# A change to a kernel

A Trainium2 kernel in raw Bass. Each change is traced through the code before it is run; then its result is given, and at the end why.

## The inputs

From the reference program:

~~~python
D_MODEL = 1024
BATCH = 1
SEQ = 1024
DEPTH = 1
SSD_HEADS = 8
SSD_HEAD_DIM = 64
SSD_INNER = SSD_HEADS * SSD_HEAD_DIM
SSD_GROUPS = 2
SSD_STATE = 128
SSD_CONV = 4
SSD_CHUNK = 128
SSD_XBC = SSD_INNER + 2 * SSD_GROUPS * SSD_STATE
DT_MIN = 0.001
DT_MAX = 0.1
MLA_HEADS = 8
MLA_NOPE = 64
MLA_ROPE = 32
MLA_QK = MLA_NOPE + MLA_ROPE
MLA_V = 64
MLA_Q_RANK = 256
MLA_KV_RANK = 128
MLA_INNER = MLA_HEADS * MLA_V
ROPE_THETA = 10000.0
ATTN_BLOCK = 128
MAX_POS_OFFSET = 4096
D_MIX = SSD_INNER + MLA_INNER
IN_SPLITS = (SSD_INNER, SSD_XBC, SSD_HEADS, MLA_Q_RANK, MLA_KV_RANK, MLA_ROPE)
D_IN_PROJ = sum(IN_SPLITS)
MOE_GROUPS = 4
MOE_EXPERTS_PER_GROUP = 8
MOE_EXPERTS = MOE_GROUPS * MOE_EXPERTS_PER_GROUP
MOE_TOP_K = 2
MOE_FF = 256
N_MOD = 6
EPS = 1e-6
kernel_name = "hymba_ssd_mla_hmoe_block"
~~~

The reference program's inputs, by name, type and shape:

~~~text
x: float32 [1, 1024, 1024]
c: float32 [1, 1024]
positions: int32 [1, 1024]
ada_w: float32 [1, 1024, 6144]
ada_b: float32 [1, 6144]
pre_norm_mix: float32 [1, 1024]
post_norm_mix: float32 [1, 1024]
pre_norm_ffn: float32 [1, 1024]
post_norm_ffn: float32 [1, 1024]
w_in: float32 [1, 1024, 1960]
conv_w: float32 [1, 4, 1024]
conv_b: float32 [1, 1024]
dt_bias: float32 [1, 8]
a_log: float32 [1, 8]
d_skip: float32 [1, 8]
ssd_norm: float32 [1, 512]
q_norm: float32 [1, 256]
w_uq: float32 [1, 256, 8, 96]
kv_norm: float32 [1, 128]
w_ukv: float32 [1, 128, 8, 128]
mla_out_norm: float32 [1, 512]
w_out: float32 [1, 1024, 1024]
w_group_router: float32 [1, 1024, 4]
b_group_router: float32 [1, 4]
w_expert_router: float32 [1, 1024, 32]
b_expert_router: float32 [1, 4, 8]
w_gate: float32 [1, 32, 1024, 256]
w_up: float32 [1, 32, 1024, 256]
w_down: float32 [1, 32, 256, 1024]
~~~

## The kernel

This version passes the check below. Parts that the changes do not touch are left out, as marked.

~~~python
import math
from contextlib import ExitStack
import numpy as np
import concourse.bass as bass
from concourse import mybir
F32 = mybir.dt.float32
BF16 = mybir.dt.bfloat16
I32 = mybir.dt.int32
ALU = mybir.AluOpType
ACT = mybir.ActivationFunctionType
AX_X = mybir.AxisListType.X
P = 128
# ... lines 13 to 18 left out
def hybrid_block(nc, x, c, positions, ada_w, ada_b, pre_norm_mix, post_norm_mix, pre_norm_ffn,
# ... lines 20 to 23 left out
    NT = T // P
    KC = D // P
    H = dt_bias.shape[1]
    TAPS, CH = conv_w.shape[1:]
    NCT = CH // P
    IN_SSD = ssd_norm.shape[1]
    HD = IN_SSD // H
    NX = IN_SSD // P
    G = (CH - IN_SSD) // (2 * P)
# ... lines 33 to 40 left out
    REST = H + RQ + RKV + ROPE
# ... lines 42 to 50 left out
    with ctx:
# ... lines 52 to 61 left out
        tri = keep("tri", [P, P])
# ... lines 63 to 88 left out
        dt_raw = keep("dt_raw", [P, NT, H])
        assert at[0] - FRONT >= 4 * D
        dtb = keep("dtb", [P, H])
        a_row = keep("a_row", [P, H])
        dsk = keep("dsk", [P, H])
# ... lines 94 to 115 left out
        def place(name, off, shape, dt=F32):
            return nc.alloc_sbuf_tensor_at(name, shape, dt, offset=REGION + off)
        W_IN_B = KC * w_in.shape[2] * 4
        R_A = 0
# ... lines 120 to 122 left out
        R_U = R_Z + NT * IN_SSD * 4
        LAT = REST - H
        R_S = R_U + NT * LAT * 4
        R_END = R_S + 24576
        w_x = place("w_x", R_A, [P, KC, CH])
        w_z = place("w_z", R_A + KC * CH * 4, [P, KC, IN_SSD])
        w_rest = place("w_rest", R_A + KC * (CH + IN_SSD) * 4, [P, KC, REST])
        hT = place("hT", R_HT, [P, KC, T])
        xbc = place("xbc", R_X, [P, NCT, T + PAD])
        zs = place("zs", R_Z, [P, NT, IN_SSD])
        u2 = place("u2", R_U, [P, NT, LAT])
        x_in = [place(f"x_in{i}", R_Z + 4096 * i if i < 7 else R_S + 16384, [P, D]) for i in range(NT)]
        acc = place("acc", R_S, [P, 2 * D])
        NQ = 4
        KQ = KC // NQ
        mod_rows4 = [place(f"mod_rows4{q}", R_S + 512 * q, [P, P]) for q in range(NQ)]
        first_rows = place("first_rows", R_S + 2048, [3 * KC, P])
        FIRST_OFF = [R_X + 8192 * i for i in range(4)] + [R_A + KC * CH * 4 + 8192 * i for i in range(3)] + [R_S + 8192]
        ada_first = [place(f"ada_first{i}", o, [P, KC // 2, 2, D // NQ]) for i, o in enumerate(FIRST_OFF)]
        ada_later = [place(f"ada_later{i}", R_S + 8192 * (i + 1), [P, 2 * D]) for i in range(2)]
        conv_tmp = [place(f"conv_tmp{i}", R_S + 16384 + 4096 * i, [P, T]) for i in range(2)]
        junk = place("junk", R_END, [P, D])
        ada_row = place("ada_row", R_U, [1, 2 * D])
        uq_nope = place("uq_nope", R_S + 8192, [P, QC, MH, NOPE])
        uq_pe = place("uq_pe", R_S + 12288, [P, QC, MH, ROPE])
        uk_nope = place("uk_nope", R_S, [P, MH, NOPE])
        uv_w = place("uv_w", R_S + 2048, [P, MH, V])
        RKC = QC + 1
        qT = [place(f"qT{h}", R_A + 4096 * h, [P, T]) for h in range(MH)]
        kT = [place(f"kT{h}", R_A + 32768 + 4096 * h, [P, T]) for h in range(MH)]
        y_mla = place("y_mla", R_A + 65536, [P, NT, INNER])
        cT = place("cT", R_HT + 4 * T, [P, RKC, T])
        k_rep = place("k_rep", R_S + 4096, [P, NT, P // ROPE, ROPE])
        v_sb = [place(f"v_sb{t}", (R_A + 81920 + 2048 * t) if t < 6 else (R_END + 2048 * (t - 6)), [P, MH, V]) for t in range(NT)]
        c_n = place("c_n", R_HT + 4 * T * (RKC + 1), [P, RKC, T])
        k_pe = place("k_pe", R_S + 19456, [P, NT, ROPE])
        rope_t = [place(f"rope_t{i}", R_S + 20480 + 512 * i, [P, MH, HR]) for i in range(4)]
        q_pe = [place(f"q_pe{i}", R_S + 22528 + 1024 * i, [P, MH * ROPE]) for i in range(2)]
        probs = [place(f"probs{i}", R_S + 4096 * i, [P, T]) for i in range(2)]
        probsT = [place(f"probsT{i}", R_S + 8192 + 4096 * i, [P, T]) for i in range(4)]
        o_sb = [place(f"o_sb{i}", R_U + 2048 * i, [P, HALF]) for i in range(2)]
        NH = NT * H
        w_out_sb = place("w_out_sb", R_A, [P, KC, D])
        wide2 = lambda name, off, n=2: [place(f"{name}{i}", off + 2048 * i, [P, IN_SSD]) for i in range(n)]
        xd = wide2("xd", R_A + 32768)
# ... lines 168 to 173 stand in the diff
        b_tok = [place(f"b_tok{i}", R_A + 61440 + 1024 * i, [P, G * P]) for i in range(2)]
        cb = [place(f"cb{i}", R_A + 63488 + 1024 * i, [P, G, P]) for i in range(2)]
        SLIM = R_U + 8192
        slim = [place(f"slim{i}", SLIM + 256 * i, [P, NT, H]) for i in range(14)]
        dt_x, dt_abs, dt_e, dt_s, dt_z, dt_r, dt_m, dt_all, adt, acs, tot, dec_in, dec_out, dec_all = slim
        big = lambda name, off: place(name, off, [P, D])
        h2_T = place("h2_T", R_A + 81920, [P, KC, P])
        cat = big("cat", R_A + 86016)
        cat_T = [place(f"cat_T{i}", o, [P, KC, P]) for i, o in enumerate((R_A + 90112, R_S))]
        h2 = [big(f"h2_{i}", R_U + 4096 * i) for i in range(2)]
        x2 = [big(f"x2_{i}", R_S + 4096 * (i + 1)) for i in range(2)]
        y_sc = big("y_sc", R_S + 12288)
# ... lines 186 to 191 stand in the diff
        LANE = HT
        front = lambda name, off, shape: nc.alloc_sbuf_tensor_at(name, shape, F32, offset=FRONT + off)
        logits = front("logits", 0, [P, NT, NG + E])
        both = front("both", 1152, [P, NT, E])
        before = front("before", 2176, [P, NT, E])
        lm, cand = (front(f"lm{i}", 3200 + 128 * i, [P, E]) for i in range(2))
        g_max = front("top0", 3584, [P, NT])
        code = front("code", 3680, [P, 1])
        g_code, g_mask = (front(f"g_code{i}", 3712 + 32 * i, [P, NG]) for i in range(2))
        rev = front("rev", 3776, [P, E])
        rank, high, lane = (front(f"rank{i}", 3904 + 64 * i, [P, 2, NT]) for i in range(3))
        g_ex = front("g_ex", 4096, [P, NT, NG])
        g_sum, e2, den = (front(f"den{i}", 4224 + 32 * i, [P, NT]) for i in range(3))
        top8 = front("top8", 4320, [P, NT, 8])
        at8 = nc.alloc_sbuf_tensor_at("at8", [P, 8], mybir.dt.uint32, offset=FRONT + 4576)
        R_RT = R_A + 161792
        R_XG = R_RT + 16384
        lane_oh = place("lane_oh", R_S + 16384, [P, 2, NT, LANE])
        lane_v = place("lane_v", R_A + 24576, [P, 2, NT - 1, LANE])
        lane_last = place("lane_last", R_A + 86016, [P, 2, LANE])
        h2_diag = place("h2_diag", R_A + 86016 + 2 * LANE * 4, [P, P])
        picked = place("picked", R_S + 20480, [P, 2, NT, E])
        prod = place("prod", R_S + 22528, [P, 2, NT, E])
        half_oh = place("half_oh", R_S + 12288, [P, 2, NT, 2 * NTILE])
        late = lambda name, i, shape: place(name, R_S + 4096 + 128 * i, shape)
        n_half, base_t, near32, incl, upto, off_row, off_hit = (late(f"late{i}", i, [P, E])[:, :] for i in range(7))
        he_f, off_f = (late(f"he{i}", 7 + i, [P, 1])[:, :] for i in range(2))
        base_j, half_j = (late(f"base_j{i}", 9 + i, [P, 2, NT]) for i in range(2))
        put_f = place("put_f", R_S + 4096 + 128 * 11, [P, NTILE])
        put_i = put_f.bitcast(I32)
        SLOT_PARTS = ((0, 0, NT), (1, 0, NT // 2), (1, NT // 2, NT))
        assert 4 * T <= 2 ** 23 and T & (T - 1) == 0
        HID_BANK = (4, 7)
        assert FF == FC * P and FC == len(HID_BANK)
        W_OFF = [R_A + 32768, R_A + 57344, R_A + 112640, R_A + 88064, R_A, R_A + 137216]
        assert len(W_OFF) == RING and all(o % 32 == 0 for o in W_OFF) and E * 4 == 128
        UNIT = 8
        SLOT = (2 * KC + 4 * FC) * FF // UNIT
        ring = place("ring", R_A, [P, (R_END + 4096) // (4 * UNIT), UNIT])
# ... lines 231 to 233 left out
        x_g = [place(f"x_g{i}", R_XG + 4096 * i, [P, D]) for i in range(2)]
        xg_T = [nc.alloc_sbuf_tensor_at(f"xg_T{i}", [P, KC, P], F32, offset=SPENT + 4096 * i) for i in range(2)]
        y_e = [place(f"y_e{i}", R_A + 24576 + 4096 * i, [P, D]) for i in range(2)]
        near_gu = place("near_gu", R_RT, [P, 2, KC * FF])
        near_dn = [nc.alloc_sbuf_tensor_at(f"near_dn{i}", [P, D], F32, offset=o) for i, o in enumerate((SPENT + 8192, FRONT))]
        hid_s = [place(f"hid_s{i}", R_A + 81920 + 1024 * i, [P, FF]) for i in range(2)]
        hid = [place(f"hid{i}", R_A + 83968 + 1024 * i, [P, FC, P]) for i in range(2)]
        hid_T = [place(f"hid_T{i}", R_A + 86016 + 1024 * i, [P, FC, P]) for i in range(2)]
        YG_OFF = [R_A + 8192 * i for i in range(NT)]
        YS_OFF = [R_A + 65536 + 4096 * i for i in range(4)] + [R_S + 4096 * i for i in range(4)]
        y_g = [place(f"y_g{i}", o, [P, 2, D]) for i, o in enumerate(YG_OFF)]
        y_sum = [place(f"y_sum{i}", o, [P, D]) for i, o in enumerate(YS_OFF)]
        PE_TILES = (1, 2, 3, 5, 6, 7)
        x2_all = place("x2_all", R_A + 88064, [P, NT, D])
        w_diag = place("w_diag", R_A + 120832, [P, 2 * len(PE_TILES), P])
        PS = ctx.enter_context(nc.psum_tensor("PS", [P, 8, HALF], F32))
        BANK = [PS[:, i, :] for i in range(8)]
        def on_pe(t):
            return sum(1 for v in PE_TILES if v < t)
        def pe_sum(t):
            n = PE_TILES.index(t) % 4 * 2
            return PS[:, n:n + 2, :].rearrange("p a n -> p (a n)")
        NAMES = """c_loaded small_loaded masks_made x_loaded0 x_loaded1 x_loaded2 x_loaded3 x_loaded4 x_loaded5 x_loaded6 x_loaded7
            win_x_loaded0 win_x_loaded1 win_x_loaded2 win_x_loaded3 win_rest_loaded ada_loaded0 ada_loaded1 hs_dve win_hi_loaded
            first_loaded0 first_loaded1 first_loaded2 first_loaded3 first_loaded4 first_loaded5 first_loaded6 first_loaded7
            first_copied first_turned first_small ada_row_loaded rows_loaded c_ready ada_step acc_ready mod1_ready mod_rows_ready
            mod_summed sq_done rstd_done xn_done xT_done hT_act hT_dve unit_done unit_act unit_dve z_done z_read
            rest_done rest_read conv_done conv_silu consts_T consts_read angle_done trig_done c_sq_done
            w_up_loaded kpe_step kpe_spread cn_done cT_done cT_read rope_step kn_done kn_act kn_dve qn_done qn_act qn_dve
            kpeT_done kpe_act kpe_dve kpe_copied pad_zeroed qpe_done qpeT_done qpe_act qpe_dve v_done v_read
            qk_done max_done exp_done pT_done pT_dve pT_act pv_done inv_done o_copied oT_done o_read dt_pos dt_exp a_exp adt_done cums_done cums_read cums_exp ssd_xT ssd_cb ssd_rows
            ssd_diag ssd_off ssd_state ssd_cbm ssd_arg ssd_xd ssd_xsk ssd_m ssd_y1 ssd_prev ssd_b ssd_exp
            ssd_xds ssd_prevd ssd_y ssd_offr fold_pool fold_pe fold_dve w_out_loaded ssd_ysum y_sq_done cat_done catT_done catT_act catT_dve yo_done
            yo_sq y_out x_res_loaded0 x_res_loaded1 x2_done x2_sq h2_half h2_done h2_stored0 h2_stored1 h2T_done
            h2T_act h2T_dve lg_done lg_read w_r_loaded rt_both w_loaded0 w_loaded1 w_loaded2 w_loaded3 w_loaded4 w_loaded5 pool_step dve_step""".split()
        S = {n: sem(n) for n in NAMES}
        LATE = """tx_done tx_act tx_dve gu_done silu_done hid_done th_done th_read dn_done ye_act ye_dve ye_stored0
# ... lines 271 to 277 stand in the diff
            hT_dve unit_done unit_act unit_dve z_done z_read rest_done rest_read conv_done conv_silu consts_T
            consts_read kpe_step kpe_spread cn_done cT_done cT_read rope_step kn_done kn_act kn_dve qn_done qn_act qn_dve
            kpeT_done kpe_act kpe_dve kpe_copied pad_zeroed qpe_done qpeT_done qpe_act qpe_dve v_done v_read w_up_loaded trig_done c_sq_done angle_done
            x_loaded2 x_loaded3 x_loaded4 x_loaded5 x_loaded6 x_loaded7 win_x_loaded1 win_x_loaded2 win_x_loaded3 qk_done max_done exp_done
            pT_done pT_dve pT_act pv_done oT_done""".split()
        S.update({new: S[old] for new, old in zip(LATE, EARLY, strict=False)})
        assert len(LATE) <= len(EARLY)
        block_in = nc.Block()
        block = block_in.__enter__()
        ROW0 = 2 * D
        PARTS = ada_w.shape[2] // ROW0
        ada_v = ada_w[0].rearrange("(p k) n -> p k n", k=KC)
        first_v = ada_w[0][:, 0:ROW0].rearrange("(p k) (s q f) -> p k s q f", k=KC, s=2, q=NQ)
        win_v = w_in[0].rearrange("(k p) n -> p k n", p=P)
        XC0, XC1 = IN_SSD, IN_SSD + CH
        col = lambda v: v[0].rearrange("(p k) -> p k", k=v.shape[1] // P)
        rows = lambda v, n=P: v.partition_broadcast(n)
        def ada_place(n):
            return ada_later[n % 2], n % 2, (n - KC) // 2 + 1
        SMALL = 12
        FIRST = HALF // P
        B1 = modc
        PAIRS = MH // 2
        UNITS = PAIRS * NT * 2
        QUAD = NT // 2
        GROUPS = UNITS // (2 * QUAD)
        QPE = MH * ROPE
        def unit(g):
            return g // (2 * NT), NT - 1 - g % (2 * NT) // 2, g % 2
        def wide_units(n):
            return sum(1 for g in range(n) if unit(g)[1] >= QUAD)
        def pe_rows(h):
            return slice(NOPE, QK) if h % 2 == 0 else slice(ROPE, NOPE)
        def nope_rows(h):
            return slice(h % 2 * NOPE, (h % 2 + 1) * NOPE)
        def depth(h):
            return QK if h % 2 == 0 else P
# ... lines 315 to 376 left out
        def _(pool):
            def link(ins):
                pool_steps[0] += 1
                ins.then_inc(S["pool_step"], 1)
                pool.wait_ge(S["pool_step"], pool_steps[0])
# ... lines 382 to 392 left out
            pool.affine_select(out=tri[:, :], in_=ones[:, :], pattern=[[1, P]], compare_op=ALU.is_ge,
# ... lines 394 to 404 left out
            for t_, v_ in ((G1, post_norm_mix), (A2, pre_norm_ffn), (G2, post_norm_ffn)):
                pool.dma_start(t_[:, :], rows(v_[0])).then_inc(S["rows_loaded"], 16)
# ... lines 407 to 422 left out
            link(pool.tensor_tensor(f(dt_x), dt_raw[:, :, :], dtb[:, :].unsqueeze(1).to_broadcast([P, NT, H]), ALU.add))
# ... lines 424 to 440 left out
            link(pool.tensor_tensor(f(adt), f(dt_all), a_row[:, :].unsqueeze(1).to_broadcast([P, NT, H]), ALU.mult))
# ... lines 442 to 459 left out
        def _(act):
# ... lines 461 to 496 left out
            act.dma_start(dtb[:, :], rows(dt_bias[0])).then_inc(S["small_loaded"], 16)
            act.dma_start(a_row[:, :], rows(a_log[0])).then_inc(S["small_loaded"], 16)
            act.dma_start(dsk[:, :], rows(d_skip[0])).then_inc(S["small_loaded"], 16)
            act.dma_start(qn_col[:, :], col(q_norm)).then_inc(S["small_loaded"], 16)
            act.dma_start(kvn_col[:, :], col(kv_norm)).then_inc(S["small_loaded"], 16)
            act.dma_start(rb_row[:, 0:NG], rows(b_group_router[0])).then_inc(S["small_loaded"], 16)
            act.dma_start(rb_row[:, NG:], rows(b_expert_router[0].rearrange("g e -> (g e)"))).then_inc(S["small_loaded"], 16)
# ... lines 504 to 523 left out
            for t in range(NT):
# ... lines 525 to 527 left out
                act.activation(zs[:, t, :], BANK[t % 2][:, 0:IN_SSD], ACT.Silu).then_inc(S["z_read"], 1)
# ... lines 529 to 591 left out
        def _(dve):
# ... lines 593 to 597 left out
            def link(ins):
                dve.wait_ge(S["dve_step"], mark(ins))
# ... lines 600 to 686 left out
            def mod_rows(part):
                dve.wait_ge(S["rows_loaded"], 48)
                first, second = ((G1, B2), (A2, G2))[part - 1]
                for q in range(4):
# ... lines 691 to 695 left out
                    elif part == 2 and q < 2:
# ... lines 697 to 739 left out
            for t in range(NT):
                dve.wait_ge(S["rest_done"], t + 1)
                dve.tensor_copy(dt_raw[:, t, :], BANK[6 + t % 2][:, 0:H])
                dve.tensor_copy(u2[:, t, :], BANK[6 + t % 2][:, H:REST]).then_inc(S["rest_read"], 1)
# ... lines 744 to 826 left out
        def _(pe):
# ... lines 828 to 876 left out
            def unit_part(n, k0, k1):
# ... lines 878 to 880 left out
                elif n == 4:
# ... lines 882 to 889 left out
            for q in range(NQ):
                for n in range(4):
                    unit_part(n, q * KQ, (q + 1) * KQ)
                    if q < NQ - 1:
# ... lines 894 to 896 left out
                        elif n == 2:
                            first_turn(q + 1)
                    elif n < 2:
# ... lines 900 to 916 left out
            def latent_T(t):
# ... lines 918 to 920 left out
                elif t >= 2:
# ... lines 922 to 926 left out
            for t in range(NT):
                if t >= 2:
                    pe.wait_ge(S["z_read"], t - 1)
                elif t == 0:
                    pe.wait_ge(S["consts_read"], 1)
                for k in range(KC):
                    last = pe.matmul(BANK[t % 2][:, 0:IN_SSD], hT[:, k, t * P:(t + 1) * P], w_z[:, k, :],
# ... lines 934 to 937 left out
                elif t == 0:
# ... lines 939 to 1065 left out
        HG = H // G
# ... lines 1067 to 1076 left out
        def load_gate_up(eng, e, r):
            load_gate(eng, e, r)
            load_up(eng, e, r)
        def load_expert(eng, e, r):
            load_gate_up(eng, e, r)
            load_down(eng, e, r)
        EB = NG
        ROUND = float(2 ** 23)
        FAR = 1.5 * ROUND
        STEPS = 23
        def gather(pool, n):
            pool.indirect_dma_start(x_g[n % 2][:, :], None, h2_rows,
                                    bass.IndirectOffsetOnAxis(ap=idx_i[:, n:n + 1], axis=0),
                                    bounds_check=T - 1, oob_is_err=False).then_inc(S[f"xg_loaded{n % 2}"], 16)
        def steps(eng, run):
            eng.wait_ge(S["pairs_made"], 1)
            n_steps = eng.snap(eng.value_load(free_i[0:1, E - 1:E], min_val=1, max_val=NTILE))
            run(0, STEPS)
            with eng.If(n_steps > STEPS):
                run(STEPS, NTILE)
        def slot_of(eng, m):
            a = eng.value_load(pair_i[m:m + 1, 0:1], min_val=0, max_val=max(W_OFF) // (4 * UNIT))
            return ring[:, bass.ds(a, SLOT), :].rearrange("p a b -> p (a b)")
        def tile(t):
            return 0 <= t < NT
        def out_bank(t):
            return 0 if t == NT - 1 else 6
        with nc.Block() as block:
            @block.sync
            def _(sp):
                def load_x(t):
                    if t >= 2:
                        sp.wait_ge(S["h2_half"], t - 1)
                        sp.wait_ge(S["h2T_done"], t - 1)
                        sp.wait_ge(S[f"x2_stored{t % 2}"], 16 * (t // 2))
                    sp.dma_start(x2[t % 2][:, :], x[0, t * P:(t + 1) * P, :]).then_inc(S[f"x_res_loaded{t % 2}"], 16)
# ... lines 1113 to 1121 stand in the diff
                        sp.wait_ge(S["cat_done"], NT)
                        load_down(sp, 1, 1)
                    sp.wait_ge(S["h2_done"], t + 1)
                    sp.dma_start(h2_rows[t * P:(t + 1) * P, :], h2[t % 2][:, :]).then_inc(S[f"h2_stored{t % 2}"], 16)
                    if t + 2 < NT:
                        load_x(t + 2)
                    if t == NT - 4:
                        sp.wait_ge(S["ssd_off"], NT - 1)
                        sp.wait_ge(S["ssd_m"], 2 * NT)
                        sp.wait_ge(S["cat_done"], 5)
                        load_expert(sp, 2, 2)
                        load_up(sp, 3, 3)
                        load_down(sp, 3, 3)
                        load_gate_up(sp, 1, 1)
                    if t == NT - 2:
                        sp.wait_ge(S["catT_done"], NT)
                        sp.wait_ge(S["yo_done"], NT - 1)
                        load_gate(sp, 3, 3)
                        sp.wait_ge(S["yo_done"], NT)
                        load_expert(sp, 4, 4)
                sp.wait_ge(S["h2_stored0"], 16 * NT // 2)
                load_gate(sp, 5, 5)
                sp.wait_ge(S["lg_done"], NT)
                load_down(sp, 5, 5)
                def landed(e):
                    for part in "wud":
                        sp.wait_ge(S[f"{part}_loaded{e % RING}"], 16 * (e // RING + 1))
                        sp.sem_inc(S[f"{part}_ready"], 1)
                def last_step(e):
                    return sp.value_load(free_i[0:1, e:e + 1], min_val=1, max_val=NTILE)
                for e in range(RING - 2):
                    landed(e)
                sp.wait_ge(S["h2_stored1"], 16 * NT // 2)
                sp.wait_ge(S["xg_loaded0"], 16)
                sp.wait_ge(S["xg_loaded1"], 16)
                load_up(sp, 5, 5)
# ... lines 1158 to 1195 left out
            def _(pool):
# ... lines 1197 to 1200 left out
                def decayed(ch):
# ... lines 1202 to 1204 left out
                    pool.tensor_tensor(heads(xds[ch % 2][:, :]), heads(xd[ch % 2][:, :]), by_head(dec_out[:, ch, :], HD),
                                       ALU.mult).then_inc(S["ssd_xds"], 1)
# ... lines 1207 to 1225 left out
                        inverse_root(pool, 3, t + 2, S["y_sq_done"], 2 * (t + 3), 2, "rstd_y")
                    if tile(t):
                        inverse_root(pool, 6, t, S["x2_sq"], t + 1, 1, "rstd_x2")
                    if 0 < t + 3 < NT - 1:
                        carried(t + 3)
                for u in range(2):
                    pool.wait_ge(S[f"h2_stored{u}"], 16 * NT // 2)
                pool.wait_ge(S["idx_read"], 1)
                gather(pool, 0)
                gather(pool, 1)
                def scatter(n):
                    b = n % 2
                    if n == 0:
                        pool.wait_ge(S["dst_read"], 1)
                    pool.wait_ge(S["ye_act"], n + 1)
                    pool.wait_ge(S["ye_dve"], n + 1)
                    pool.indirect_dma_start(y_rows, bass.IndirectOffsetOnAxis(ap=dst_i[:, n:n + 1], axis=0),
                                            y_e[b][:, :], None,
                                            bounds_check=2 * T - 1, oob_is_err=False).then_inc(S[f"ye_stored{b}"], 16)
                def run(lo, hi):
                    for n in range(lo, hi):
                        if n >= 2:
                            pool.wait_ge(S["tx_done"], n - 1)
                            gather(pool, n)
                        if n >= lo + 3:
                            scatter(n - 3)
                    for n in range(hi - 3, hi):
                        scatter(n)
                    for b in range(2):
                        pool.wait_ge(S[f"ye_stored{b}"], 16 * len(range(b, hi, 2)))
                steps(pool, run)
                for t in range(NT):
                    inverse_root(pool, 7, t, S["ysum_sq"], t + 1)
            @block.tensor
            def _(pe):
                adt_f = adt[:, :, :].rearrange("p t h -> p (t h)")
# ... lines 1262 to 1267 stand in the diff
                    for _ in range(n):
                        pe.matmul(BANK[bank][:, 0:P], ident[:, :], ones[:, :], start=True, stop=True)
# ... lines 1270 to 1275 stand in the diff
                        h = g * HG + j
                        last = pe.matmul(BANK[2][:, j * P:(j + 1) * P], adt[:, ch, h:h + 1].to_broadcast([P, P]),
                                         tri[:, :], start=True, stop=True)
                    last.then_inc(S["ssd_rows"], 1)
                def turned(ch):
                    if ch:
                        pe.wait_ge(S["ssd_prev"], ch)
                    for j in range(NX):
                        last = pe.transpose(BANK[0][:, j * P:(j + 1) * P], chan(j, ch), ident[:, :])
                    last.then_inc(S["ssd_xT"], 1)
                    if ch:
                        pe.wait_ge(S["ssd_b"], ch)
                        pe.wait_ge(S["ssd_cbm"], ch)
                    for g in range(G):
                        pe.transpose(BANK[1][:, g * P:(g + 1) * P], chan(NX + g, ch), ident[:, :])
                    for g in range(G):
                        last = pe.matmul(BANK[1][:, (G + g) * P:(G + g + 1) * P], chan(NX + g, ch), chan(NX + G + g, ch),
                                         start=True, stop=True)
                    last.then_inc(S["ssd_cb"], 1)
                def states(ch):
                    if ch:
                        pe.wait_ge(S["ssd_prev"], ch)
                        pe.wait_ge(S["ssd_y1"], ch)
                        for g in range(G):
                            last = pe.matmul(BANK[3][:, g * GC:(g + 1) * GC], chan(NX + G + g, ch),
                                             state[:, g * GC:(g + 1) * GC], start=True, stop=True)
                        last.then_inc(S["ssd_off"], 1)
                    if ch < NT - 1:
                        pe.wait_ge(S["ssd_b"], ch + 1)
                        pe.wait_ge(S["ssd_xsk"], ch + 1)
                        pe.wait_ge(S["ssd_xds"], ch + 1)
                        for g in range(G):
                            last = pe.matmul(BANK[0][:, g * GC:(g + 1) * GC], b_tok[ch % 2][:, g * P:(g + 1) * P],
                                             xds[ch % 2][:, g * GC:(g + 1) * GC], start=True, stop=True)
                        last.then_inc(S["ssd_state"], 1)
                def diagonal(ch):
                    pe.wait_ge(S["ssd_xd"], ch + 1)
                    if ch:
                        pe.wait_ge(S["ssd_offr"], ch)
                    for h in range(H):
                        if h % HG == 0:
                            pe.wait_ge(S["ssd_m"], 2 * ch + h // HG + 1)
                        last = pe.matmul(BANK[3][:, h * HD:(h + 1) * HD],
                                         decay[ch % 2 * 2 + h // HG][:, h % HG * P:(h % HG + 1) * P],
                                         xd[ch % 2][:, h * HD:(h + 1) * HD], start=True, stop=True)
                    last.then_inc(S["ssd_diag"], 1)
                def cat_T_of(t):
# ... lines 1323 to 1328 stand in the diff
                    if t >= 3:
                        pe.wait_ge(S["lg_read"], t - 2)
                    for k in range(KC):
                        last = pe.transpose(BANK[4 + k // 4][:, k % 4 * P:(k % 4 + 1) * P], cat[:, k::KC], ident[:, :])
                    last.then_inc(S["catT_done"], 1)
                def project(t, m0, m1):
                    for m in range(m0, m1):
                        j, k = m // KC, m % KC
                        if m == 0:
                            pe.wait_ge(S["catT_act"], t + 1)
                            pe.wait_ge(S["catT_dve"], t + 1)
                            if t == NT - 1:
                                pe.wait_ge(S["ssd_xsk"], NT)
                                pe.wait_ge(S["ssd_b"], NT)
                                pe.wait_ge(S["ssd_cbm"], NT)
                            elif t:
                                pe.wait_ge(S["y_out"], t)
                            else:
                                pe.wait_ge(S["cums_read"], 2)
                        last = pe.matmul(BANK[out_bank(t) + j], cat_T[t % 2][:, k, :],
                                         w_out_sb[:, k, j * HALF:(j + 1) * HALF], start=(k == 0), stop=(k == KC - 1))
                        if m == 2 * KC - 1:
                            last.then_inc(S["yo_done"], 1)
                def h2_T_of(t):
                    pe.wait_ge(S["x2_done"], t + 1)
                    pe.wait_ge(S["catT_act"], min(t + 3, NT))
                    pe.wait_ge(S["catT_dve"], min(t + 3, NT))
                    if t:
                        pe.wait_ge(S["lg_read"], t)
                    for k in range(KC):
                        last = pe.transpose(BANK[4 + k // 4][:, k % 4 * P:(k % 4 + 1) * P], x2[t % 2][:, k::KC], ident[:, :])
                        if k == KC // 2 - 1:
                            last.then_inc(S["x2T_half"], 1)
                    last.then_inc(S["h2T_done"], 1)
                def route(t):
                    pe.wait_ge(S["h2T_dve"], t + 1)
# ... lines 1365 to 1369 left out
                for t in range(-3, NT):
# ... lines 1371 to 1391 left out
                    if t == -3:
                        pe.wait_ge(S["cums_read"], 2)
# ... lines 1394 to 1422 left out
                pe.wait_ge(S["h2_scaled"], 1)
                for j in range(D // HALF):
                    last = pe.matmul(BANK[6 + j], h2_diag[:, :], y_sc[:, j * HALF:(j + 1) * HALF], start=False, stop=True)
                last.then_inc(S["h2_sum"], 1)
# ... lines 1427 to 1430 left out
                pe.matmul(BANK[2][:, 0:E], ones[:, :], both[:, NT - 1, :], start=False, stop=True).then_inc(S["counts_done"], 1)
                pe.matmul(BANK[3][:, 0:E], tri_lt[:, :], both[:, NT - 1, :], start=False, stop=True).then_inc(S["ranks_done"], 1)
                busy(5, 14)
                pe.wait_ge(S["h2_done"], NT)
                for i, (j, t0, t1) in enumerate(SLOT_PARTS):
                    pe.wait_ge(S["slots_done"], i + 1)
                    pe.wait_ge(S["lanes_scaled"], j + 1)
# ... lines 1438 to 1440 left out
                last.then_inc(S["idx_done"], 1)
# ... lines 1442 to 1525 left out
            def _(act):
                act.wait_ge(S["cums_read"], 3)
# ... lines 1528 to 1535 left out
                def exp_of(ch, g):
                    act.wait_ge(S["ssd_arg"], 2 * ch + g + 1)
                    d = decay[ch % 2 * 2 + g][:, :]
                    act.activation(d, d, ACT.Exp).then_inc(S["ssd_exp"], 1)
                def y_squares(t):
                    if t >= 2:
                        act.wait_ge(S["yo_sq"], t - 1)
                    elif t:
# ... lines 1544 to 1548 left out
                    act.activation(junk[:, 0:IN_SSD], zs[:, t, :], ACT.Square, scale=IN_SSD ** -0.5,
# ... lines 1550 to 1596 left out
                for j in range(2):
                    act.wait_ge(S["lanes_made"], j + 1)
                    for t in range(NT - 1):
                        last = act.activation(lane_v[:, j, t, :], lane_oh[:, j, t, :], ACT.Copy, scale=v_tab[:, j, t:t + 1])
                    last.then_inc(S["lanes_scaled"], 1)
                    if j == 0:
                        act.wait_ge(S["h2_sum"], 1)
                        act.wait_ge(S["h2_stored1"], 16 * (NT // 2 - 1))
                        act.activation(h2[1][:, :], PS[:, 6:8, :].rearrange("p a n -> p (a n)"), ACT.Copy).then_inc(S["h2_done"], 1)
                act.wait_ge(S["route_act"], 1)
                act.activation(g_ex[:, :, :], g_ex[:, :, :], ACT.Exp).then_inc(S["router_exp"], 1)
                act.wait_ge(S["route_act"], 2)
                act.activation(e2[:, :], e2[:, :], ACT.Exp).then_inc(S["router_exp"], 1)
# ... lines 1610 to 1631 left out
                def nearer(n, w, need):
# ... lines 1633 to 1638 left out
                    act.wait_ge(S["u_ready"], need)
                    act.sem_inc(S["u_here"], 1)
                def nearer_down(n, w, need):
                    act.wait_ge(S["d_ready"], need)
                    act.sem_inc(S["d_here"], 1)
# ... lines 1644 to 1653 left out
                    for n in range(lo, hi):
                        if n + 1 < hi:
                            src = source(n + 1)
                        silu(n)
                        if n + 1 < hi:
                            tx(n + 1)
                            nearer(n + 1, *src)
                        y_of(n)
                        if n + 1 < hi:
                            nearer_down(n + 1, *src)
                steps(act, run)
                def scaled(t):
                    act.wait_ge(S[f"yg_loaded{t}"], 16)
                    act.activation(y_sum[t][:, :], y_g[t][:, 0, :], ACT.Copy, scale=wts[:, 0, t:t + 1])\
                        .then_inc(S["ya_scaled"], 1)
                scaled(0)
                for t in range(NT):
                    if t + 1 < NT and t + 1 not in PE_TILES:
                        scaled(t + 1)
                    if t in PE_TILES:
                        act.wait_ge(S["ysum_pe"], PE_TILES.index(t) + 1)
                    else:
                        act.wait_ge(S["ysum_done"], t + 1 - on_pe(t))
                    if t:
                        act.wait_ge(S["ysum_sq"], t)
                    act.activation(junk[:, :], pe_sum(t) if t in PE_TILES else y_sum[t][:, :], ACT.Square, scale=D ** -0.5,
                                   accum_out=stat[:, 7, t:t + 1]).then_inc(S["ysum_sq"], 1)
            @block.vector
            def _(dve):
                def link(ins):
                    step_dve[0] += 1
                    ins.then_inc(S["dve_step"], 1)
                    dve.wait_ge(S["dve_step"], step_dve[0])
                dve.wait_ge(S["cums_done"], 1)
                flat = lambda t: t[:, :, :].rearrange("p t h -> p (t h)")
                heads = lambda v: v.rearrange("p (h d) -> p h d", d=HD)
                dve.tensor_copy(flat(acs), BANK[6][:, 0:NH]).then_inc(S["cums_read"], 1)
# ... lines 1691 to 1696 stand in the diff
                    dve.wait_ge(S["ssd_xT"], ch + 1)
                    if ch >= 2:
                        dve.wait_ge(S["ssd_diag"], ch - 1)
                        dve.wait_ge(S["ssd_xds"], ch - 1)
                    dve.tensor_tensor(heads(xd[ch % 2][:, :]), heads(BANK[0]), by_head(dt_all[:, ch, :], HD), ALU.mult)\
                        .then_inc(S["ssd_xd"], 1)
                def xsk_of(ch):
                    if ch >= 2:
                        dve.wait_ge(S["ssd_ysum"], ch - 1)
                    dve.tensor_tensor(heads(xsk[ch % 2][:, :]), heads(BANK[0]), by_head(dsk[:, :], HD), ALU.mult)\
                        .then_inc(S["ssd_xsk"], 1)
                def cb_of(ch):
                    dve.wait_ge(S["ssd_b"], ch + 1)
                    dve.tensor_tensor(cb[ch % 2][:, :, :], BANK[1][:, G * P:2 * G * P].rearrange("p (g l) -> p g l", g=G),
# ... lines 1711 to 1718 stand in the diff
                    if g == 0:
                        dve.wait_ge(S["ssd_cbm"], ch + 1)
                    d = decay[ch % 2 * 2 + g][:, :].rearrange("p (h l) -> p h l", l=P)
                    dve.wait_ge(S["ssd_exp"], 2 * ch + g + 1)
                    dve.tensor_tensor(d, d, cb[ch % 2][:, g:g + 1, :].to_broadcast([P, HG, P]), ALU.mult)\
                        .then_inc(S["ssd_m"], 1)
                def y_off(ch):
                    if ch == 1:
                        dve.wait_ge(S["cums_exp"], 1)
                    if ch >= 2:
                        dve.wait_ge(S["ssd_y"], ch - 1)
                    dve.wait_ge(S["ssd_off"], ch)
                    dve.tensor_tensor(heads(y_part[ch % 2][:, :]), heads(BANK[3]), by_head(dec_in[:, ch, :], HD), ALU.mult)\
                        .then_inc(S["ssd_offr"], 1)
                def state_of(ch):
                    dve.wait_ge(S["ssd_state"], ch + 1)
                    if ch:
                        dve.wait_ge(S["ssd_prevd"], ch)
                        dve.wait_ge(S["ssd_off"], ch)
                        ins = dve.tensor_tensor(state[:, :], BANK[0], state_d[:, :], ALU.add)
                    else:
                        ins = dve.tensor_copy(state[:, :], BANK[0])
                    ins.then_inc(S["ssd_prev"], 1)
                def y_diag(ch):
                    y = y_part[ch % 2][:, :]
                    dve.wait_ge(S["ssd_diag"], ch + 1)
                    if ch:
                        dve.wait_ge(S["ssd_offr"], ch)
                        ins = dve.tensor_tensor(y, BANK[3], y, ALU.add)
                    else:
                        ins = dve.tensor_copy(y, BANK[3])
                    ins.then_inc(S["ssd_y1"], 1)
                def joined(t):
                    dve.wait_ge(S["rstd_y"], t + 1)
                    if t:
                        dve.wait_ge(S["catT_done"], t)
                    dve.tensor_scalar(cat[:, 0:IN_SSD], zs[:, t, :], rstd[:, 3, t:t + 1], None, ALU.mult)
                    dve.tensor_scalar(cat[:, IN_SSD:], y_mla[:, t, :], rstd[:, 4, t:t + 1], None, ALU.mult)\
# ... lines 1757 to 1782 left out
                def h2T_half(t):
                    dve.wait_ge(S["x2T_half"], t + 1)
# ... lines 1785 to 1825 left out
                def lanes(j):
                    dve.tensor_tensor(lane_oh[:, j, 0:EARLY_T, :], iota_row[:, 0:LANE].unsqueeze(1).to_broadcast([P, EARLY_T, LANE]),
                                           lane[:, j, 0:EARLY_T].unsqueeze(2).to_broadcast([P, EARLY_T, LANE]), ALU.is_equal)\
                        .then_inc(S["lanes_made"], 1)
# ... lines 1830 to 1898 left out
                dve.tensor_scalar(h2_diag[:, :], ident[:, :], rstd[:, 6, NT - 1:NT], None, ALU.mult).then_inc(S["h2_scaled"], 1)
# ... lines 1900 to 1906 left out
                dve.wait_ge(S["counts_done"], 1)
                halves = mark(dve.tensor_scalar(n_half, BANK[2][:, 0:E], 1.0, 1.0 / HT, ALU.max, ALU.mult))
                dve.wait_ge(S["ranks_done"], 1)
# ... lines 1910 to 1933 left out
                for j, t0, t1 in SLOT_PARTS:
                    dve.tensor_tensor(half_oh[:, j, t0:t1, :], iota_row[:, 0:2 * NTILE].unsqueeze(1).to_broadcast([P, t1 - t0, 2 * NTILE]),
                                      half_j[:, j, t0:t1].unsqueeze(2).to_broadcast([P, t1 - t0, 2 * NTILE]), ALU.is_equal)\
                        .then_inc(S["slots_done"], 1)
                dve.wait_ge(S["idx_done"], 1)
# ... lines 1939 to 1941 left out
                dve.tensor_scalar(idx_i[:, :], put_i[:, :], 1, 2 * T - 1, ALU.logical_shift_right, ALU.bitwise_and).then_inc(S["idx_read"], 1)
                dve.tensor_scalar(dst_i[:, :], put_i[:, :], 4 * T - 1, None, ALU.bitwise_and).then_inc(S["dst_read"], 1)
                dve.tensor_tensor(g_ex[:, :, :], logits[:, :, 0:NG], wide(g_max, NG), ALU.subtract).then_inc(S["route_act"], 1)
                dve.tensor_tensor(e2[:, :], top8[:, :, 1], top8[:, :, 0], ALU.subtract).then_inc(S["route_act"], 1)
# ... lines 1946 to 1960 left out
                dve.wait_ge(S["router_exp"], 2)
# ... lines 1962 to 1993 left out
                def nearer(n, w):
                    dve.wait_ge(S["u_here"], n + 1)
# ... lines 1996 to 1998 left out
                def nearer_down(n, w):
                    dve.wait_ge(S["d_here"], n + 1)
# ... lines 2001 to 2048 left out
def kernel(**inputs):
# ... lines 2050 to 2055 left out
    for name in _INS:
        a = _np.ascontiguousarray(inputs[name])
        arrays[f"in_{name}_dram"] = a
        args.append(nc.dram_tensor(f"in_{name}_dram", a.shape, _mybir.dt.from_np(a.dtype), kind="ExternalInput").ap())
    shape = inputs["x"].shape
    args.append(nc.dram_tensor("out_0_dram", shape, _mybir.dt.float32, kind="ExternalOutput").ap())
# ... lines 2062 to 2064 left out
~~~

## The check

Each version is built for the chip and then run in the instruction-level simulator with its race detector on. The run must end, and the outputs must be finite and agree with the reference within bounds. A version can fail by a data race, a semaphore race, a deadlock, NaN or inf, wrong values, a read of memory that it has not written, or a refusal by the build. The simulator fills memory that was never written with NaN and refuses most reads of bytes that still belong to an earlier tile.

## Change 1, to the kernel above

~~~diff
--- before.py
+++ after.py
@@ -168,6 +168,7 @@
         xds = wide2("xds", R_A + 36864)
         xsk = wide2("xsk", R_A + 40960)
         decay = wide2("decay", R_A + 45056, 4)
+        decay_pair = [place(f"decay_pair{i}", R_A + 45056 + 4096 * i, [P, 2 * IN_SSD]) for i in range(2)]
         y_part = wide2("y_part", R_A + 53248)
         state = wide2("state", R_A + 57344, 1)[0]
         state_d = wide2("state_d", R_A + 59392, 1)[0]
@@ -186,6 +187,9 @@
         h2_rows = nc.dram_tensor("h2_rows", [T, D], F32).ap()
         y_rows = nc.dram_tensor("y_rows", [2 * T, D], F32).ap()
         x2_rows = nc.dram_tensor("x2_rows", [T, D], F32).ap()
+        acs_rows = nc.dram_tensor("acs_rows", [NT, H * P], F32).ap()
+        acs_T = place("acs_T", SLIM, [NH, P])
+        PE_ROWS = 2
         w_r = place("w_r", SLIM + 14 * 256, [P, KC, NG + E])
         fold = place("fold", R_U + 4096, [P, KC, P])
         fold_r = place("fold_r", R_U + 4096, [P, KC, NG + E])
@@ -271,7 +275,7 @@
             ye_stored1 w_ready tx_half x2_stored0 x2_stored1 x2_back near_half near_gu_act near_gu_dve near_dn_act near_dn_dve pair_step pairs_made xg_loaded0 xg_loaded1 ya_scaled ysum_done ysum_sq o_scaled o_done o_stored yg_loaded0 yg_loaded1 yg_loaded2
             yg_loaded3 yg_loaded4 yg_loaded5 yg_loaded6 yg_loaded7 moe_stored w_diag ysum_pe
             rstd_y rstd_yo rstd_x2 rank_early rev_made gate_done u_loaded0 u_loaded1 u_loaded2 u_loaded3 u_loaded4 u_loaded5
-            d_loaded0 d_loaded1 d_loaded2 d_loaded3 d_loaded4 d_loaded5 u_ready d_ready u_here d_here router_exp route_act ranks_done slots_done idx_done idx_read dst_read lanes_made lanes_scaled x2T_half counts_done h2_scaled h2_sum""".split()
+            d_loaded0 d_loaded1 d_loaded2 d_loaded3 d_loaded4 d_loaded5 u_ready d_ready u_here d_here router_exp route_act ranks_done slots_done idx_done idx_read dst_read lanes_made lanes_scaled x2T_half counts_done h2_scaled h2_sum acs_out rows_here0 rows_here1""".split()
         EARLY = """x_loaded0 x_loaded1 win_x_loaded0 win_rest_loaded ada_loaded0 ada_loaded1 first_loaded2 ada_row_loaded
             first_loaded0 first_loaded1 first_loaded3 first_loaded4 first_loaded5 first_loaded6 first_loaded7 first_copied first_turned
             c_ready ada_step acc_ready mod1_ready mod_rows_ready mod_summed sq_done xn_done xT_done hT_act
@@ -1113,9 +1117,20 @@
                 sp.dma_start(w_out_sb[:, :, :], w_out[0].rearrange("(p k) n -> p k n", k=KC)).then_inc(S["w_out_loaded"], 16)
                 load_x(0)
                 load_x(1)
+                def spread_rows(ch):
+                    sp.wait_ge(S["ssd_diag"], ch - 1)
+                    sp.dma_start(decay_pair[ch % 2][:, :], rows(acs_rows[ch])).then_inc(S[f"rows_here{ch % 2}"], 16)
+                sp.wait_ge(S["cums_read"], 4)
+                sp.wait_ge(S["ssd_xds"], 1)
+                sp.dma_start(acs_rows.rearrange("c (h l) -> (c h) l", l=P), acs_T[:, :]).then_inc(S["acs_out"], 16)
+                sp.wait_ge(S["acs_out"], 16)
+                spread_rows(2)
+                spread_rows(3)
                 for t in range(NT):
                     sp.wait_ge(S["x2_done"], t + 1)
                     sp.dma_start(x2_rows[t * P:(t + 1) * P, :], x2[t % 2][:, :]).then_inc(S[f"x2_stored{t % 2}"], 16)
+                    if t + 4 < NT:
+                        spread_rows(t + 4)
                     if t == NT - 3:
                         sp.wait_ge(S["ssd_y"], NT)
                         load_expert(sp, 0, 0)
@@ -1262,6 +1277,7 @@
                 pe.wait_ge(S["adt_done"], 1)
                 pe.matmul(BANK[6][:, 0:NH], tri[:, :], adt_f, start=True, stop=True)
                 pe.matmul(BANK[7][:, 0:NH], ones[:, :], adt_f, start=True, stop=True).then_inc(S["cums_done"], 1)
+                pe.matmul(BANK[4][0:NH, 0:P], adt_f, tri[:, :], start=True, stop=True).then_inc(S["cums_done"], 1)
                 pe.wait_ge(S["fold_pool"], 1)
                 pe.matmul(BANK[5][:, 0:NG + E], ones[:, :], fold_r[:, 0, :], start=True, stop=True).then_inc(S["fold_pe"], 1)
                 def busy(bank, n):
@@ -1270,6 +1286,8 @@
                 def chan(ct, ch):
                     return xbc[:, ct, PAD + ch * P:PAD + (ch + 1) * P]
                 def decay_rows(ch, g):
+                    if ch >= PE_ROWS:
+                        return
                     if ch or g:
                         pe.wait_ge(S["ssd_arg"], 2 * ch + g)
                     for j in range(HG):
@@ -1323,6 +1341,7 @@
                     pe.wait_ge(S["cat_done"], t + 1)
                     if t == 0:
                         pe.wait_ge(S["fold_dve"], 1)
+                        pe.wait_ge(S["cums_read"], 4)
                     if t:
                         pe.wait_ge(S["catT_act"], t)
                         pe.wait_ge(S["catT_dve"], t)
@@ -1691,6 +1710,8 @@
                 dve.tensor_copy(flat(tot), BANK[7][:, 0:NH]).then_inc(S["cums_read"], 1)
                 dve.wait_ge(S["cums_read"], 2)
                 dve.tensor_tensor(flat(dec_out), flat(tot), flat(acs), ALU.subtract).then_inc(S["cums_read"], 1)
+                dve.wait_ge(S["cums_done"], 2)
+                dve.tensor_copy(acs_T[:, :], BANK[4][0:NH, 0:P]).then_inc(S["cums_read"], 1)
                 dve.wait_ge(S["fold_pe"], 1)
                 dve.tensor_tensor(rb_row[:, :], BANK[5][:, 0:NG + E], rb_row[:, :], ALU.add).then_inc(S["fold_dve"], 1)
                 def xd_of(ch):
@@ -1711,8 +1732,12 @@
                                       tri[:, :].unsqueeze(1).to_broadcast([P, G, P]), ALU.mult).then_inc(S["ssd_cbm"], 1)
                 def arg_of(ch, g):
                     d = decay[ch % 2 * 2 + g][:, :]
-                    dve.wait_ge(S["ssd_rows"], 2 * ch + g + 1)
-                    link(dve.tensor_tensor(d.rearrange("p (h l) -> p h l", l=P), BANK[2].rearrange("p (h l) -> p h l", l=P),
+                    if ch < PE_ROWS:
+                        dve.wait_ge(S["ssd_rows"], 2 * ch + g + 1)
+                    elif g == 0:
+                        dve.wait_ge(S[f"rows_here{ch % 2}"], 16 * (ch // 2))
+                    spread = BANK[2] if ch < PE_ROWS else d
+                    link(dve.tensor_tensor(d.rearrange("p (h l) -> p h l", l=P), spread.rearrange("p (h l) -> p h l", l=P),
                                            by_head(acs[:, ch, g * HG:(g + 1) * HG], P), ALU.subtract))
                     dve.tensor_scalar(d, d, 0.0, None, ALU.min).then_inc(S["ssd_arg"], 1)
                 def masked(ch, g):
~~~

### Trace

1. The hunks, in order.
- SBUF: `decay_pair`, 2 x [P, 1024] at R_A + 45056 and R_A + 49152, over `decay`.
- DRAM `acs_rows` [8, 1024]; SBUF `acs_T` [64, 128] at SLIM; `PE_ROWS = 2`.
- Names: `acs_out rows_here0 rows_here1` appended to LATE.
- SP: one store of `acs_T`, `spread_rows(2)`, `spread_rows(3)`, then `spread_rows(t + 4)` in the loop.
- PE: a matmul into BANK[4][0:64, 0:128] with a second `cums_done`; `decay_rows` returns for ch >= 2; `cat_T_of(0)` waits `cums_read` 4.
- DVE: a copy BANK[4] to `acs_T` with a fourth `cums_read`; `arg_of` takes d itself as input for ch >= 2.

2. Addresses. `decay = wide2("decay", R_A + 45056, 4)` has 2048-byte tiles, so decay[2b + g] begins at 45056 + 4096b + 2048g. `decay_pair[b]` covers exactly decay[2b] and decay[2b + 1]. The end, 53248, is where `y_part` begins. `acs_T` has 512 bytes per partition, so it covers slim[0] and slim[1], which are `dt_x` and `dt_abs`. Each slim tile is 8 * 8 * 4 = 256 bytes. `acs`, `tot`, `dec_in` and the others lie past them.

3. Are `dt_x` and `dt_abs` dead when `acs_T` is written? The Pool's chain goes dt_x, ..., dt_all, then adt as `f(dt_all)` times `a_row`. PE waits `adt_done`, DVE waits `cums_done` 2 behind it. The printed later readers use `adt`, `tot`, `dt_all`, `acs`, `dec_in` and `dec_out`. No printed line touches `dt_x` after `adt`. The Pool's opening lines of the second block are left out; nothing printed there names these tiles. `w_r` begins at SLIM + 3584, and `h2` and `fold` end at SLIM.

4. Are the values the same? The old row for head h is adt[:, ch, h] broadcast as the stationary operand against `tri`: every output row is sum_k adt[k] tri[k, l]. The new product has `adt_f` [128, 64] stationary and `tri` moving, so row ch * 8 + h holds that same sum. The rearrange `"c (h l) -> (c h) l"` puts it at acs_rows[ch, h * 128 + l]. A broadcast gives decay_pair[., h * 128 + l], so h = 0..3 falls into decay g = 0 and h = 4..7 into g = 1, as `by_head(acs[:, ch, g * HG:...])` expects. All 64 rows are written before any is read. The sums agree.

5. Operand legality. The matmul is K = 128, M = 64, N = 128 in fp32, 512 bytes of one bank. VectorE reads PSUM and writes SBUF on 64 partitions. SP's DMA touches only SBUF and DRAM. `rows(acs_rows[ch])` is the one-dimensional form of `rows(v[0])`; a repeated source is allowed. The in-place `tensor_tensor` has one aligned full overlap, element for element, and `link` waits before the `min`. All start at partition 0, so no quadrant mismatch arises.

6. Semaphore aliases. LATE counted: 12 on its first line, 44 through `ysum_pe`, 56 at `u_loaded5`, 62 at `d_loaded5`, 79 at `h2_sum`. The three new ones are 80, 81, 82. EARLY counted: 27 through `hT_act`, 38 at `consts_T`, 51 at `qn_dve`, 66 at `angle_done`, 75 at `win_x_loaded3`, 79 at `pT_done`, 83 at `oT_done`. So `acs_out` is `pT_dve`, `rows_here0` is `pT_act`, `rows_here1` is `pv_done`. 82 <= 83 holds the assert. These are attention semaphores, of the same group as `pT_done`, already reused as `h2_sum`. The clearing lines are left out.

7. `cums_done` and `cums_read`. PE increments `cums_done` twice, in order (the Trainium skill's TensorE page has matmuls complete in program order). DVE waits 1, then 2. `cums_read` gets 1, 2, 3, 4, all from DVE. Waits at 2 and 3 elsewhere ask for earlier counts and stay true. SP waits 4 before reading `acs_T`.

8. BANK[4]. The new matmul writes it at the block's start; DVE reads it behind `cums_done` 2. The next printed writer is `cat_T_of(0)`, now behind `cums_read` 4, and every later bank-4 user on PE follows. The fold matmul uses BANK[5], another bank. Could a `busy` call hit bank 4 in between? The printed call is `busy(5, 14)`; others may stand in left-out lines.

9. Overwriting decay by DMA. `spread_rows(ch)` waits `ssd_diag` ch - 1: for ch = 2, diagonal(0) done; ch = 3, diagonal(1); ch = 7, diagonal(5). diagonal(ch - 2) waits both `ssd_m` counts of its chunk, behind `ssd_exp`, behind `ssd_arg`. So DVE, ACT and PE are all finished with that pair before the DMA.

10. Landing. `rows_here0` gets 16, 32, 48 for ch 2, 4, 6, and `16 * (ch // 2)` is 16, 32, 48. `rows_here1` for 3, 5, 7 likewise gives 16, 32, 48. Can two DMAs on one semaphore overlap? spread_rows(4) needs diagonal(2), which needs arg_of(2, 0), which waited for 16. So only one is in flight per semaphore, which answers the Trainium skill's DMA page warning on shared counts. For g = 1 there is no wait, but g = 0 precedes it on the same DVE queue and its wait covers all 4096 bytes. The DRAM read-after-write is closed by `sp.wait_ge(S["acs_out"], 16)`.

11. Removed PE waits. For ch >= 2 the `ssd_arg` wait and the `ssd_rows` increment go together; `arg_of` waits `ssd_rows` only up to 4, and ch 0 and 1 give four. Does a later bank-2 writer lose order? DVE's last bank-2 read of the decay rows is arg_of(1, 1), before `ssd_m` 4, which diagonal(1) waits for on PE. Closed.

12. Deadlock on SP at the start. The waits are `cums_read` 4, `ssd_xds` 1, `acs_out` 16, `ssd_diag` 1, then 2. `load_x(0)` and `load_x(1)` are issued before them. Chunks 0 and 1 use the PE rows, so diagonal(1) needs nothing further from SP. Closed.

13. Deadlock in the loop. spread_rows(t + 4) follows `x2_done` t + 1, so DVE must reach x2 of tile t before it waits in arg_of(t + 4, 0). The DVE loop body is left out. Printed neighbours: Pool at trip t takes `inverse_root` for y of t + 2, then for x2 of t, then `carried(t + 3)`; trips start at -3. So trip t handles chunk t + 3. With arg_of(t + 3) in trip t the rows were requested in trip t - 1: trip 1, chunk 4, after x2 of tile 0. The last, chunk 7 in trip 4, is requested after x2 of tile 3. If arg_of(t + 4) stands ahead in trip t, it is safe only after x2(t). The other condition, diagonal(t + 2), belongs to trip t. SP's intervening waits, `h2_done` t and load_x(t + 1) on `h2_half` t, concern tile t - 1. `ssd_m` 16 is awaited at SP's t = 4, after spread_rows(7) at t = 3. No cycle is visible; the residual risk is the unprinted order.

14. Weighing. Values, aliases, reuse of the pair and landing counts all close. The riskiest new access is the DMA into `decay_pair`, closed by `sp.wait_ge(S["ssd_diag"], ch - 1)` and `rows_here`. What remains open is a hang, should DVE take arg_of(t + 4) ahead of x2(t), and less so a hidden use of bank 4. The forecast is a pass.

Verdict before the run: it passes the check (chance of passing: 77 in 100).

### Result

The version read memory that it had not written, or went out of bounds.

~~~text
RuntimeError: Attempt to read data for sbuf tensor decay0_186 (id: 143) accessed memory that's potentially conflicting with
  - decay_pair0_190 (line 117, 
~~~

## Trying a fix

The message refuses a read through `decay0_186` because the bytes conflict with `decay_pair0_190`; it is cut after "line 117, ", the line in `place`. `decay` and `decay_pair` are separate allocations over R_A + 45056 to 53248. `spread_rows(2)` writes pair 0 through `decay_pair0`. DVE then waits for `rows_here0`, and `arg_of(2, 0)` takes `spread = d`, a read through `decay0` before any new write through it. Order and addresses are right; the bytes belong to the other tile. The added `decay_pair` line set this off. A repair can give the DMA and all compute accesses one owner. Slicing the four `decay` halves from the two pairs does so at one place and also mends `decay1` to `decay3`. `acs_T` is written and read under its own name.

~~~diff
--- before.py
+++ after.py
@@ -168,6 +168,6 @@
         xds = wide2("xds", R_A + 36864)
         xsk = wide2("xsk", R_A + 40960)
-        decay = wide2("decay", R_A + 45056, 4)
         decay_pair = [place(f"decay_pair{i}", R_A + 45056 + 4096 * i, [P, 2 * IN_SSD]) for i in range(2)]
+        decay = [decay_pair[i // 2][:, i % 2 * IN_SSD:(i % 2 + 1) * IN_SSD] for i in range(4)]
         y_part = wide2("y_part", R_A + 53248)
         state = wide2("state", R_A + 57344, 1)[0]
~~~

DVE, ACT, PE and the DMA now name the same two tensors, so no read crosses to another owner. Offsets and sizes are unchanged, and the printed users slice `decay` again just as they slice the `BANK` views. No space or semaphore count changes. The failure came at chunk 2, so later chunks are untested: the left-out DVE order could still hang against `x2_done`, and a left-out use of bank 4 could conflict. A pass is more likely than not. Chance of passing: 82 in 100.

The patched version passed the check.

The run confirms that with one owner for each pair the version ends with right values, so the hang against `x2_done` and a clash in bank 4 did not show; it was not run on a chip. The patch only quiets the check: bytes, waits and instructions stay as they were, and nothing of the change is given up. That "The failure came at chunk 2" is an inference from the printed order; no message states the chunk.

## Why change 1 failed

The rule comes from the check's text: the simulator "refuses most reads of bytes that still belong to an earlier tile", and ownership goes by tensor, not by address alone. Before the change, chunk 2 wrote `decay` from `BANK[2]` under its own name before any read, which protected these lines.

On the printed lines a chip would read the intended bytes: the addresses coincide and the read waits for the full 16, after which, by the Trainium skill's DMA page, the data has landed. So only the checker objects.

The trace in hindsight. Step 2 set down that "`decay_pair[b]` covers exactly decay[2b] and decay[2b + 1]" and took equal addresses as enough. Steps 9 and 10 then argued the order of the DMA and the read and closed, without asking under which name the bytes were written. The printed `sp.dma_start(decay_pair[ch % 2][:, :], ...)` beside `d = decay[ch % 2 * 2 + g][:, :]` was enough to raise that question.

What steps 2, 9 and 10 say of addresses and order holds. Step 14 called the DMA into `decay_pair` the riskiest access but closed it by ordering alone; its claim that "reuse of the pair" closes is false for this check, and so is its forecast of a pass. The hang left open in step 13 is not borne out: the patched version keeps every wait shown there and passes.

To carry over. Where a change adds a second allocation over an existing buffer and fills it under the new name, check that every read of what was written under that name uses that name or a view of it; matching addresses and a correct wait do not satisfy this simulator.
